# A change to a kernel

A Trainium2 kernel in raw Bass. Each change is traced through the code before it is run; then its result is given, and at the end why.

## The inputs

From the reference program:

~~~python
D_MODEL = 1024
BATCH = 1
SEQ = 1024
DEPTH = 2
DEC_BATCH = 8
DEC_SEQ = 1
PAST_LEN = 2048
PAGE_SIZE = 128
HEAD_DIM = 64
MIX_WIDTH = D_MODEL
N_HEADS = MIX_WIDTH // HEAD_DIM
H_A = N_HEADS // 2
H_B = N_HEADS - H_A
W_A = H_A * HEAD_DIM
W_B = H_B * HEAD_DIM
DILATED_PATTERNS = ((128, 1), (512, 4), (2048, 16))
WIN_MAX = max(w for w, _ in DILATED_PATTERNS)
BAND_BLOCK = 128
ROPE_THETA = 500000.0
ROT_DIM = HEAD_DIM // 4
MLSTM_CHUNK = 128
D_FF = 11 * D_MODEL // 4
CONV_W = 3
PLE_DIM = 256
RMS_EPS = 1e-6
NEG_INF = -1e30
IN_SPLITS = (W_A, 2 * W_A, 3 * W_A, 3 * W_A + W_B, 3 * W_A + 2 * W_B, 3 * W_A + 3 * W_B, 3 * W_A + 4 * W_B)
IN_COLS = 3 * W_A + 4 * W_B + 2 * H_B
kernel_name = 'dilated_mlstm_hybrid_step'
_drawn_inputs = setup_inputs
def setup_inputs(seed: int = 0) -> dict:
    key = jax.random.key(seed)
    ks = jax.random.split(key, 28)
    f32 = jnp.float32
    nrm = lambda k, shape, scale: jax.random.normal(k, shape, f32) * scale
    gain = lambda k, shape: 1.0 + 0.05 * jax.random.normal(k, shape, f32)
    w_buf = min(WIN_MAX, PAST_LEN)
    b_gates = jnp.concatenate([nrm(ks[10], (DEPTH, H_B), 0.1),
                               3.0 + 2.0 * jax.random.uniform(ks[11], (DEPTH, H_B), f32)], axis=-1)
    return {
        'x_prompt': nrm(ks[0], (BATCH, SEQ, D_MODEL), 1.0),
        'x_sample': nrm(ks[1], (DEC_BATCH, DEC_SEQ, D_MODEL), 1.0),
        'cache_win_k': nrm(ks[2], (DEPTH, DEC_BATCH, w_buf, H_A, HEAD_DIM), 1.0),
        'cache_win_v': nrm(ks[3], (DEPTH, DEC_BATCH, w_buf, H_A, HEAD_DIM), 1.0),
        'state_C': nrm(ks[4], (DEPTH, DEC_BATCH, H_B, HEAD_DIM, HEAD_DIM), 0.1),
        'state_n': nrm(ks[5], (DEPTH, DEC_BATCH, H_B, HEAD_DIM), 0.5),
        'state_m': nrm(ks[6], (DEPTH, DEC_BATCH, H_B), 0.5),
        'state_conv': nrm(ks[7], (DEPTH, DEC_BATCH, CONV_W - 1, D_FF), 1.0),
        'p_prompt': nrm(ks[8], (DEPTH, BATCH, SEQ, PLE_DIM), 1.0),
        'p_sample': nrm(ks[9], (DEPTH, DEC_BATCH, DEC_SEQ, PLE_DIM), 1.0),
        'norm_mix': gain(ks[12], (DEPTH, D_MODEL)),
        'w_in': nrm(ks[13], (DEPTH, D_MODEL, IN_COLS), D_MODEL ** -0.5),
        'q_norm': gain(ks[14], (DEPTH, HEAD_DIM)),
        'k_norm': gain(ks[15], (DEPTH, HEAD_DIM)),
        'b_gates': b_gates,
        'out_norm_a': gain(ks[16], (DEPTH, W_A)),
        'out_norm_b': gain(ks[17], (DEPTH, W_B)),
        'w_out': nrm(ks[18], (DEPTH, MIX_WIDTH, D_MODEL), MIX_WIDTH ** -0.5),
        'norm_ffn': gain(ks[19], (DEPTH, D_MODEL)),
        'w_up': nrm(ks[20], (DEPTH, D_MODEL, 2 * D_FF), D_MODEL ** -0.5),
        'conv_w': nrm(ks[21], (DEPTH, CONV_W, D_FF), CONV_W ** -0.5),
        'conv_b': nrm(ks[22], (DEPTH, D_FF), 0.02),
        'w_down': nrm(ks[23], (DEPTH, D_FF, D_MODEL), D_FF ** -0.5),
        'norm_ple': gain(ks[24], (DEPTH, D_MODEL)),
        'w_ple_gate': nrm(ks[25], (DEPTH, D_MODEL, D_MODEL), D_MODEL ** -0.5),
        'w_ple_proj': nrm(ks[26], (DEPTH, PLE_DIM, D_MODEL), PLE_DIM ** -0.5),
    }
def setup_inputs(seed=0):
    import zlib
    import numpy as np
    out = dict(_drawn_inputs(seed))
    spreads = {}
    factors = {'conv_b': 3.434, 'norm_ple': 4.709}
    for name, (base, spread) in spreads.items():
        noise = np.random.default_rng([zlib.crc32(name.encode()), seed]).standard_normal(out[name].shape)
        drawn = base * np.exp(spread * noise) if base else spread * noise
        out[name] = __import__('jax').numpy.asarray(drawn.astype(out[name].dtype))
    for name, factor in factors.items():
        out[name] = (out[name] * factor).astype(out[name].dtype)
    return out
~~~

## The kernel

This version passes the check below. Parts that the changes do not touch are left out, as marked.

~~~python
from contextlib import ExitStack
import math
import numpy as np
import concourse.bass as bass
from concourse import mybir
F32 = mybir.dt.float32
F32R = mybir.dt.float32r
I32 = mybir.dt.int32
ALU = mybir.AluOpType
ACT = mybir.ActivationFunctionType
AX = mybir.AxisListType
P = 128
# ... lines 13 to 16 left out
NB = 8
TOK = SEQ + NB
NT = SEQ // P
CH = TOK // 3
PAST = 2048
HD = 64
NH = 8
WA = NH * HD
PAIRS = NH // 2
# ... lines 26 to 29 left out
CW = 3
PLE = 256
EPS = 1e-6
SCALE = HD ** -0.5
# ... lines 34 to 41 left out
NVEC = 2 * NB + CW + 1
# ... lines 43 to 135 left out
        return i - 1 if t in (0, 2, 3, 4) else i
    return i if (p, t) == (PAIRS + 1, 0) else i - 1
ROUND = {3: (0, 0), 4: (0, 1), 5: (1, 0), 7: (1, 1)}
# ... lines 139 to 145 stand in the diff
    w_hi=NBLK, w_split=NBLK * PIECES, gemm_done=GEMM_ALL, vec_in=32, x_spilled=64, x_back0=16, x_back1=16, ygain_in=16, gout_in=32,
    split_hi=72, split_lo=72, sq_ready=72, sq_used=72, ss_ready=7, rstd_done=6, root_first=6, rcol_done=1,
    tile_first=6, tile_summed=6, gz_abs=1, gz_ln=1, lf_done=1, gates_read=9, z_done=72, qk_norm=12, qk_ssq=12, qk_rs=12, turned=40, q_evac=20, k_evac=20,
    s_ready=32, s_masked=64, p_done=64, t0_ready=64, t1_ready=32, pt0=64, pt1=32, o_ready=32, oc_done=32, ob_ready=32, o_read=32,
    o_exp=4, ysq_done=32, yb_done=32, ya_rs=1, ya_done=8, pz_set=1, yb_stored0=64, yb_stored1=112, z_stored0=384, z_stored1=384, gr_ready=1, rows_done=1, iw_done=4, gc_ready=1,
    uc_done=1, em_done=1, mg_stored=48, r_in=48, ib_ready=4, rb_ready=8, rm_done=8, d_done=64,
    yr_sum=2, yr_first=2, a_ready=32, sc_done=32, ws_done=32, n_ready=32, n_read=32, u_ready=32, c_upd=36, ct_ready=4, ct_done=4,
    c_stored=192, zb_in=48, mz_in=208, mo_in=16, kq_used=24, st_ready=1, sp_max=1, sp_exp=1, pj_ready=1, pj_back=1, pj_done=1,
    k_in0=192, k_in1=192, v_in0=96, v_in1=96, v_in2=96, v_in3=96, q_in0=64, q_in1=64, v_used=24, so_done=1,
    sc_exp_in=1, sc_exp=1, sa_done=1, sa_stored=16, mem_done=1, mh_stored=32, cst_in=16, cs_out=16, cst_out=32,
    ys_in=48, yt_ready=9, yn_done=9, yh_done=18, yl_done=18, yst_in0=32, yst_in1=32, yst_in2=32, yst_in3=32, wo_done=24,
    gate_read=66, conv_1=66, gelu_done=66, y_val=66, y_hi=66, y_lo=66, dn_read=264, p_in=32, pt_ready=9,
    pt_hi=9, pt_lo=9, pg_sc=24, pg_sig=24, ple_done=24, tl_ready=3, tl_done=3, tl_stored=96, cs_copied=16,
)
# ... lines 160 to 163 left out
def since(l):
    def at(sem, v):
        return sem, l * PER[sem.name] - FIRST.get(sem.name, 0) + v
    return at
class Steps:
    def __init__(self, eng, step):
        self.eng, self.step, self.n = eng, step, {}
    def __call__(self, ins, sem=None, wait=True):
        sem = self.step if sem is None else sem
        key = sem.name
        self.n[key] = self.n.get(key, 0) + 1
# ... lines 175 to 177 left out
def build(nc, A, O):
    with ExitStack() as ctx:
# ... lines 180 to 183 left out
        def shared(name, shape, before, stack=ctx):
# ... lines 185 to 188 left out
        lo, lof = shared("lo", [P, KT, TOK], "vectors")
# ... lines 190 to 192 left out
        ident = sb("ident", [P, P])
# ... lines 194 to 214 left out
        kvb = sb("kvb", [P, 4, WA], F32, mid)
# ... lines 216 to 240 left out
        mh = sb("mh", [P, 2, HD // 2], F32, mid)
# ... lines 242 to 256 left out
        ps = ctx.enter_context(nc.psum_tensor("ps", [P, 8, 512], F32))
# ... lines 258 to 260 left out
        Zd = nc.dram_tensor("z_scratch", [7, NB, WA], F32).ap()
# ... lines 262 to 269 left out
        act_step, dve_step = sem("act_step"), sem("dve_step")
# ... lines 271 to 279 left out
        z_done, qk_norm, qk_ssq, qk_rs, turned, q_evac, k_evac = [sem(n) for n in (
            "z_done", "qk_norm", "qk_ssq", "qk_rs", "turned", "q_evac", "k_evac")]
# ... lines 282 to 293 left out
        a_ready, sc_done, ws_done, n_ready, n_read, u_ready, c_upd, ct_ready, ct_done, c_stored = [sem(n) for n in (
            "a_ready", "sc_done", "ws_done", "n_ready", "n_read", "u_ready", "c_upd", "ct_ready", "ct_done", "c_stored")]
        zb_in, mz_in, mo_in = sem("zb_in"), sem("mz_in"), sem("mo_in")
        kq_used, st_ready, sp_max, sp_exp, pj_ready, pj_back, pj_done = [sem(n) for n in (
            "kq_used", "st_ready", "sp_max", "sp_exp", "pj_ready", "pj_back", "pj_done")]
# ... lines 299 to 313 left out
        ctx.enter_context(nc.allow_non_contiguous_dma(reason="small vectors"))
# ... lines 315 to 352 left out
        sums = stages[3]
        def cs_rows(l, r, n):
            return early[32 * l + r:32 * l + r + n, 0:DFF]
# ... lines 356 to 366 stand in the diff
            if s >= 16:
                return lof[:, 4096 + (s - 16) * WA:4096 + (s - 15) * WA].rearrange("p (k n) -> p k n", k=4)
            return hif.rearrange("p (k n) -> p k n", k=KT)[:, 4 * (s % 2):4 * (s % 2) + 4, tok(s // 2)]
        def y_stage(t):
            if t < 2:
                return kvb[:, 2 * t:2 * t + 2, :].rearrange("p a c -> p (a c)")
# ... lines 373 to 377 left out
        def one_hot(h, n, g=0):
            return ident[32 * g:32 * g + NH, 32 * g + h:32 * g + h + 1].to_broadcast([NH, n])
# ... lines 380 to 382 left out
        def _(sp):
# ... lines 384 to 392 left out
            sp.dma_start(ident[:, :], A["c_ident"]).then_inc(ident_in, 16)
# ... lines 394 to 426 left out
            for l in range(DEPTH):
# ... lines 428 to 440 left out
                def store_pair(p):
                    z, h2, first = p % 2, p % PAIRS, 0 if p < PAIRS else 3
                    cols = slice(h2 * P, h2 * P + P)
                    if p < PAIRS:
                        sp.wait_ge(*at(qk_norm, 3 * (p + 1)))
                    sp.wait_ge(*at(z_done, (NT + 1) * (p + 1)))
                    for c in range(2):
                        sp.dma_start(Zd[first + c, :, cols], zt[0:NB, z, NT, c * P:(c + 1) * P]).then_inc(z_stored[z], 16)
                    vv = zt[0:NB, z, NT, VO:OG].rearrange("p (e d) -> p e d", e=2)[:, :, 0:HD]
                    sp.dma_start(Zd[first + 2, :, cols].rearrange("b (e d) -> b e d", e=2), vv).then_inc(z_stored[z], 16)
                    if p < PAIRS:
# ... lines 452 to 454 left out
                        for e in range(2):
                            a = VO + e * (HD + 1)
                            sp.dma_start(vo[:, :, 2 * h2 + e, :], zt[:, z, 0:NT, a:a + HD]).then_inc(z_stored[z], 16)
# ... lines 458 to 460 left out
                        sp.dma_start(vs[:, 2 * h2:2 * h2 + 2, :], vv).then_inc(z_stored[z], 16)
                def store_memory(q):
                    sp.wait_ge(*at(ct_done, q + 1))
                    cp = O["C_p"][l].rearrange("z h v k -> v (z h) k")
                    sp.dma_start(cp[:, 2 * q:2 * q + 2, :], cT[:, :].rearrange("v (h k) -> v h k", h=2)).then_inc(c_stored, 16)
                    npv = O["n_p"][l].rearrange("z h k -> (z h k)").rearrange("(q a) -> q a", a=1)
                    for e in range(2):
                        a = e * (HD + 1) + HD
                        sp.dma_start(npv[q * P + e * HD:q * P + (e + 1) * HD, :], Cst2[e * HD:(e + 1) * HD, q % 2, a:a + 1]).then_inc(c_stored, 16)
                def load_keys(i):
                    b, r = divmod(i, 3)
                    if i >= 2:
                        sp.wait_ge(*at(kq_used, i - 1))
                    if r == 0:
                        sp.dma_start(kvb[:, 2 + b % 2, :], Zd[0, b:b + 1, :].to_broadcast([P, WA])).then_inc(q_in[b % 2], 16)
                    sp.dma_start(kvb[:, i % 2, :], cached("cache_win_k", b, r)).then_inc(k_in[i % 2], 16)
# ... lines 477 to 483 left out
                def load_strips(t):
                    sp.wait_ge(*at(gemm_done, GEMM_IN + (NT + 1) * (2 * PAIRS - 1) + t + 1))
                    load_values(2 * t)
                    load_values(2 * t + 1)
# ... lines 488 to 509 left out
                for p in range(PAIRS, 2 * PAIRS - 1):
                    h2 = p % PAIRS
                    if p == PAIRS:
                        for z in range(2):
                            sp.wait_ge(*at(z_stored[z], stored_value(PAIRS - 2 + z)))
                        load_keys(0)
                        load_keys(1)
                        sp.wait_ge(*at(rows_done, 1))
                        for g in range(1, 4):
                            sp.dma_start(rowr[32 * g:32 * g + NH, :], rowr[0:NH, :]).then_inc(r_in, 16)
                        sp.dma_start(Gd[0], gz[0:NB, NT, 0:NH]).then_inc(mg_stored, 16)
# ... lines 521 to 531 stand in the diff
                            for j in range(2):
                                sp.dma_start(mg[x:P:2, j:j + 1], Gd[j].rearrange("b h -> (b h)").rearrange("(q a) -> q a", a=1)).then_inc(mz_in, 16)
                            sp.dma_start(mg[x:P:2, 2:3], A["state_m"][l].rearrange("b h -> (b h)").rearrange("(q a) -> q a", a=1)).then_inc(mz_in, 16)
                            sp.dma_start(mn[x:P:2, :], A["state_n"][l].rearrange("b h k -> (b h) k")).then_inc(mz_in, 16)
# ... lines 536 to 538 left out
                    sp.wait_ge(*at(o_exp, h2 + 1))
                    sp.dma_start(Zd[6, :, h2 * P:h2 * P + P], zt[0:NB, p % 2, NT, OG:ZW]).then_inc(z_stored[p % 2], 16)
                    sp.wait_ge(*at(yb_done, NT * (h2 + 1)))
                    yv = Yd[0:SEQ, p * P:p * P + P].rearrange("(t p) c -> p t c", p=P)
                    sp.dma_start(yv, yb[:, :, :]).then_inc(yb_stored[1], 16)
                    store_memory(h2)
                last = 2 * PAIRS - 1
# ... lines 546 to 553 stand in the diff
                sp.dma_start(mz[:, 2 * HD:2 * HD + 32], Zd[5].rearrange("b (r d) -> (b r) d", d=32)).then_inc(mz_in, 16)
                sp.dma_start(lof[:, 0:2048], A["state_C"][l].rearrange("b h (x v) k -> (b h x) (v k)", x=2)).then_inc(cst_in, 16)
                load_pair(2 * PAIRS + 1)
                for i in range(16, 19):
                    load_values(i)
                sp.wait_ge(*at(rb_ready, 2 * PAIRS))
# ... lines 560 to 565 stand in the diff
                sp.dma_start(Zd[6, :, WA - P:WA], zt[0:NB, last % 2, NT, OG:ZW]).then_inc(z_stored[last % 2], 16)
                sp.wait_ge(*at(z_stored[1], stored_value(last)))
                sp.dma_start(mz[:, 2 * HD + 32:3 * HD], Zd[6].rearrange("b (r d) -> (b r) d", d=32)).then_inc(mo_in, 16)
# ... lines 569 to 573 left out
                sp.dma_start(O["C_s"][l].rearrange("b h (x v) k -> (b h x) (v k)", x=2), lof[:, 0:2048]).then_inc(cs_out, 16)
# ... lines 575 to 579 left out
                sp.dma_start(Hd.rearrange("b (r d) -> (b r) d", d=32), mh[:, 0, :]).then_inc(mh_stored, 16)
                sp.dma_start(Sd[1].rearrange("b (r d) -> (b r) d", d=32), mh[:, 1, :]).then_inc(mh_stored, 16)
# ... lines 582 to 638 left out
            sp.wait_ge(c_stored, DEPTH * PER["c_stored"])
# ... lines 640 to 688 left out
        def _(pe):
# ... lines 690 to 712 left out
            def turn_x(t):
# ... lines 714 to 719 left out
                for k in range(KT):
                    mm = nc.tensor.transpose(ps[:, 2 * (t % 2) + k // 4, (k % 4) * m:(k % 4 + 1) * m],
                                             stages[s][0:m, k * P:(k + 1) * P], ident[0:m, 0:m])
                mm.then_inc(x_turned, 1)
            def turn_vectors():
# ... lines 725 to 727 left out
                for l in range(DEPTH):
                    for f in range(FT):
                        mm = nc.tensor.transpose(ps[:, l, f * NVEC:(f + 1) * NVEC], cs_rows(l, 0, NVEC)[:, f * P:(f + 1) * P],
                                                 ident[32 * l:32 * l + NVEC, 32 * l:32 * l + NVEC])
                mm.then_inc(vectors_turned, 1)
            pe.wait_ge(ident_in, 16)
            for t in range(5):
                turn_x(t)
                if t == 1:
                    n = DEPTH * 3 * KT
                    pe.wait_ge(gst_in, 16 * 3 * DEPTH)
                    nc.tensor.transpose(ps[:, 6, 0:n], gst_rows(0, n), ident[0:n, 0:n]).then_inc(vectors_turned, 1)
            pe.wait_ge(const_set, 7)
            pe.wait_ge(vectors_set, 1)
            for l in range(DEPTH):
                at = since(l)
                B = l * NBLK
                def products(p, first, last):
                    width = in_width(p)
                    for n in range(first, last):
                        t, k = divmod(n, KT)
                        i = p * (NT + 1) + t
                        if k == 0 and p:
                            if 1 <= p <= PAIRS and t == 1:
                                pe.wait_ge(*at(pt1, far(NU * (p - 1))))
                            else:
                                pe.wait_ge(*at(z_done, z_before(p, t)))
                        elif k == 0 and t >= 5:
                            pe.wait_ge(*at(z_done, t - 4 if t == 5 else t - 3))
                        elif k == 0 and t == 4:
# ... lines 758 to 776 left out
                def turn_third(p, x, j):
# ... lines 778 to 783 left out
                    for i, t in enumerate(range(NT)[third(x)]):
                        mm = nc.tensor.transpose(ps[:, 6, i * P:(i + 1) * P], zt[:, p % 2, t, j * P:(j + 1) * P], ident[:, :])
                    mm.then_inc(turned, 1)
                def turn_qk(p):
                    pe.wait_ge(*at(z_done, (NT + 1) * p + NT))
                    for half in range(2):
                        for j in range(2):
                            if half == 1 and j == 1:
                                pe.wait_ge(*at(q_evac, turned_value(p, 0)))
                            for x in range(4):
                                mm = nc.tensor.transpose(ps[:, ((5, 0), (1, 5))[half][j], x * P:(x + 1) * P],
                                                         zt[:, p % 2, 4 * half + x, j * P:(j + 1) * P], ident[:, :])
# ... lines 796 to 809 left out
                def turn_p(p, u):
# ... lines 811 to 813 left out
                    for half in range(qb // 4 + 1):
# ... lines 815 to 818 left out
                        for kb in range(4 * half, min(qb + 1, 4 * half + 4)):
                            a = (g % 2) * SEQ + kb * P
                            mm = nc.tensor.transpose(ps[:, 4 + half, (kb % 4) * P:(kb % 4 + 1) * P], att[:, a:a + P], ident[:, :])
# ... lines 822 to 835 left out
                def turn_back(p, qb):
                    pe.wait_ge(*at(oc_done, NT * p + qb + 1))
                    nc.tensor.transpose(ps[:, 6, P:2 * P], oa[:, :], ident[:, :]).then_inc(ob_ready, 1)
                pe.wait_ge(*at(tl_done, 0))
                for t in range(NT):
# ... lines 841 to 844 left out
                    elif l == 0 and t == 3:
                        turn_vectors()
                    elif t == 1:
# ... lines 848 to 850 left out
                pe.wait_ge(*at(z_done, 6))
# ... lines 852 to 856 left out
                pe.wait_ge(*at(z_done, NT))
                scores(0, 0)
                pe.wait_ge(*at(k_evac, 1))
                for p in range(PAIRS):
                    for u in range(NU):
# ... lines 862 to 864 left out
                        elif e and p + 1 < PAIRS:
# ... lines 866 to 897 left out
                def gate_rows():
                    for j in range(4):
                        for x in range(4):
                            t = 4 * (j % 2) + x
                            mm = nc.tensor.transpose(ps[0:NH, j, x * P:(x + 1) * P],
                                                     gz[:, t, (j // 2) * NH:(j // 2 + 1) * NH], ident[:, :])
                    mm.then_inc(gr_ready, 1)
                def gate_columns():
                    pe.wait_ge(*at(rows_done, 1))
                    for c in range(NT):
                        nc.tensor.transpose(ps[:, 4, c * NH:(c + 1) * NH], att[0:NH, c * P:(c + 1) * P],
                                            ident[0:NH, 0:NH])
                        mm = nc.tensor.transpose(ps[:, 4, 64 + c * NH:64 + (c + 1) * NH],
                                                 att[0:NH, 3 * SEQ + c * P:3 * SEQ + (c + 1) * P], ident[0:NH, 0:NH])
# ... lines 912 to 916 left out
                def turn_y(t):
# ... lines 918 to 925 left out
                    for k in range(KT):
                        mm = nc.tensor.transpose(ps[:, y_bank(t) + k // 4, (k % 4) * m:(k % 4 + 1) * m],
                                                 y_stage(t)[0:m, k * P:(k + 1) * P], ident[0:m, 0:m])
                    mm.then_inc(yt_ready, 1)
                for q in range(PAIRS):
# ... lines 931 to 935 left out
                    def kq(c):
# ... lines 937 to 939 left out
                            r = slice(HD * e, HD * e + HD)
                            mm = nc.tensor.matmul(ps[:, e, 0:P], kT[r, c * P:(c + 1) * P],
                                                  qT[r, c * P:(c + 1) * P], start=True, stop=True)
# ... lines 943 to 955 stand in the diff
                            nc.tensor.matmul(ps[0:HD, 6, :].rearrange("p (k n) -> p k n", k=4), pZ[:, a:a + HD], value_place(i), start=(i == 0), stop=(i == 23)).then_inc(v_used, 1)
                    if q == 0:
# ... lines 958 to 962 left out
                        pe.wait_ge(*at(em_done, 1))
                    else:
# ... lines 965 to 975 stand in the diff
                    pe.wait_ge(*at(n_read, NT * q))
                    for e in range(2):
# ... lines 978 to 994 left out
                    for c in range(NT):
# ... lines 996 to 1002 left out
                                              zt[:, p % 2, c, VO:OG], start=True, stop=True)
                        mm.then_inc(u_ready, 1)
# ... lines 1005 to 1011 stand in the diff
                        for e in range(2):
                            zc = VO + e * (HD + 1)
# ... lines 1014 to 1019 left out
                        nc.tensor.matmul(ps[:, 3 + c % 2, 0:2 * (HD + 1)], att[:, 2 * SEQ + c * P:2 * SEQ + (c + 1) * P],
                                         Cst, start=False, stop=True).then_inc(n_ready, 1)
# ... lines 1022 to 1027 stand in the diff
                        turn_y(1)
                    pe.wait_ge(*at(c_upd, 9 * (q + 1)))
                    for e in range(2):
                        mm = nc.tensor.transpose(ps[0:HD, turned_bank(q), e * P:(e + 1) * P], Cst[:, e * (HD + 1):e * (HD + 1) + HD], ident[:, :])
                    mm.then_inc(ct_ready, 1)
                pe.wait_ge(*at(n_read, NT * PAIRS))
                def turn_embedding(t):
# ... lines 1035 to 1041 left out
                    for k in range(2):
                        mm = nc.tensor.transpose(ps[:, t % 2, k * m:(k + 1) * m], src[:, k * P:(k + 1) * P], ident[0:m, 0:m])
# ... lines 1044 to 1046 left out
                for c in range(3):
# ... lines 1048 to 1050 left out
                    for o in range(KT):
# ... lines 1052 to 1056 left out
                        elif j >= 3:
# ... lines 1058 to 1124 left out
                def turn_tail(g):
# ... lines 1126 to 1129 left out
                    for f in range(8 * g, min(8 * g + 8, FT)):
                        mm = nc.tensor.transpose(ps[0:2 + NB, 6 + (f % 8) // 4, (f % 4) * P:(f % 4 + 1) * P],
                                                 tail[:, f, :], ident[:, :])
                    mm.then_inc(tl_ready, 1)
                pe.wait_ge(*at(y_val, 6 * FG))
                for j in range(24):
# ... lines 1136 to 1142 left out
                    elif j == 2:
# ... lines 1144 to 1162 left out
            for t in range(NT + 1):
# ... lines 1164 to 1167 left out
                for k in range(KT):
                    mm = nc.tensor.transpose(ps[0:m, 2 * (t % 2) + k // 4, (k % 4) * P:(k % 4 + 1) * P], X[:, k, tok(t)], ident[:, :])
                mm.then_inc(x_turned, 1)
        @block.scalar
        def _(act):
            do = Steps(act, act_step)
            def scale_block(g, first, last):
# ... lines 1175 to 1177 left out
                for k in range(first, last):
                    w = raw[:, s, k * 256:(k + 1) * 256]
                    do(nc.scalar.activation(w, w, ACT.Identity, scale=gout[:, k:k + 1]), wait=(k + 1 == last))
# ... lines 1181 to 1197 left out
            def row_root(at, i, c):
                act.wait_ge(*at(ss_ready, 3 * i + c - 1))
                y = acc[:, col(c)]
                do(nc.scalar.activation(y, ps[:, sum_bank(i, c), 0:CH], ACT.Ln, scale=1.0 / D, bias=eps[:, :]))
                do(nc.scalar.activation(y, y, ACT.Exp, scale=-0.5), root_first)
            def square_sum(t):
                do(nc.scalar.activation(acc[:, 0:D], stages[t][:, :], ACT.Square, accum_out=yrs[:, t:t + 1]), x_sum_a)
            def high(l, i, c, k):
                n = (3 * l + i) * KT + k
                do(nc.scalar.activation(hi[:, k, col(c)], X[:, k, col(c)], ACT.Identity, scale=gains[:, n:n + 1]), split_hi, wait=False)
# ... lines 1208 to 1226 left out
            for l in range(DEPTH):
                at = since(l)
                B = l * NBLK
                def z_evac(p, t):
# ... lines 1231 to 1244 left out
                    do(nc.scalar.activation(zt[0:m, z, t, 0:2 * P], src[:, 0:2 * P], ACT.Identity, scale=r), wait=False)
                    if p >= PAIRS:
                        do(nc.scalar.activation(zt[0:m, z, t, OG:ZW], src[:, 3 * P:4 * P], ACT.Identity, scale=r), wait=False)
                    v = zt[0:m, z, t, VO:OG].rearrange("p (e d) -> p e d", e=2)[:, :, 0:HD]
                    do(nc.scalar.activation(v, src[:, 2 * P:3 * P].rearrange("p (e d) -> p e d", e=2), ACT.Identity, scale=r), z_done)
# ... lines 1250 to 1257 left out
                def thin_scale(p):
                    z, r = p % 2, rcol[0:NB, NT:NT + 1]
                    act.wait_ge(*at(tile_summed, THIN.index(p) + 1))
                    if p >= PAIRS:
                        og = zt[0:NB, z, NT, OG:ZW]
                        do(nc.scalar.activation(og, og, ACT.Identity, scale=r), wait=False)
                    qk = zt[0:NB, z, NT, 0:2 * P]
                    do(nc.scalar.activation(qk, qk, ACT.Identity, scale=r), wait=False)
                    v = zt[0:NB, z, NT, VO:OG].rearrange("p (e d) -> p e d", e=2)[:, :, 0:HD]
                    do(nc.scalar.activation(v, v, ACT.Identity, scale=r), z_done)
# ... lines 1268 to 1279 left out
                def probabilities(p, u):
# ... lines 1281 to 1284 left out
                    do(nc.scalar.activation(s, s, ACT.Exp, scale=SCALE, bias=nm[:, g % 2:g % 2 + 1],
                                             accum_out=dsum[:, g // 2 % 3, g % 2:g % 2 + 1]), p_done, wait=False)
# ... lines 1287 to 1297 left out
                def head_root(p, x):
                    hc = slice(12 * x, 12 * x + 12)
                    act.wait_ge(*at(qk_ssq, 3 * p + x + 1))
                    do(nc.scalar.activation(qs36[:, 1, hc], qs36[:, 0, hc], ACT.Ln, scale=1.0 / HD, bias=eps[:, :]))
                    do(nc.scalar.activation(qs36[:, 1, hc], qs36[:, 1, hc], ACT.Exp, scale=-0.5), qk_rs, wait=False)
# ... lines 1303 to 1311 left out
                for t in range(NT + 1):
# ... lines 1313 to 1317 left out
                    elif t == NT - 1:
# ... lines 1319 to 1321 left out
                for p in range(PAIRS):
                    for u in range(NU):
# ... lines 1324 to 1335 left out
                        elif p + 1 < PAIRS:
# ... lines 1337 to 1345 left out
                        if p == 0 and u == 9:
                            act.wait_ge(*at(gz_abs, 1))
                            do(nc.scalar.activation(gt[:, :, :], gt[:, :, :], ACT.Exp, scale=-1.0))
                            do(nc.scalar.activation(gt[:, :, :], gt[:, :, :], ACT.Ln, bias=one1[:, :]), gz_ln)
                def output_gates(p):
                    act.wait_ge(*at(z_done, (NT + 1) * (p + 1)))
                    own = [zt[:, p % 2, 0:NT, OG:ZW], zt[0:NB, p % 2, NT, OG:ZW]]
                    for og in own:
                        do(nc.scalar.activation(og, og, ACT.Exp, scale=-1.0), wait=(og is own[1]))
                    for og in own:
                        do(nc.scalar.activation(og, og, ACT.Ln, bias=one1[0:og.shape[0], :]), wait=(og is own[1]))
                    for og in own:
                        do(nc.scalar.activation(og, og, ACT.Exp, scale=-1.0), o_exp if og is own[1] else None, wait=False)
                def output_squares(q, c):
                    act.wait_ge(*at(n_read, NT * q + c + 1))
                    do(nc.scalar.activation(oa[:, :], yb[:, c, :], ACT.Square, accum_out=ysq[:, q, c:c + 1]), ysq_done)
                def y_root_first(n, first, end):
                    own = slice(NT + 1 + first, NT + 1 + end)
                    act.wait_ge(*at(yr_sum, n))
                    do(nc.scalar.activation(yrs[:, own], ssq[:, own], ACT.Ln, scale=1.0 / WA, bias=eps[:, :]))
                    do(nc.scalar.activation(yrs[:, own], yrs[:, own], ACT.Exp, scale=-0.5), yr_first)
                def y_first(t):
# ... lines 1368 to 1370 left out
                    do(nc.scalar.activation(y, y, ACT.Identity, scale=yrs[:, t:t + 1]), ya_done, wait=False)
                for q in range(PAIRS):
# ... lines 1373 to 1381 left out
                    if q == 0:
# ... lines 1383 to 1385 left out
                        do(nc.scalar.activation(em[:, :, :], ps[:, 4, 64:128].rearrange("p (c h) -> p c h", c=NT), ACT.Exp, scale=-1.0), em_done)
# ... lines 1387 to 1393 left out
                    for c in range(NT):
                        do(nc.scalar.activation(att[:, 2 * SEQ + c * P:2 * SEQ + (c + 1) * P], ps[:, 3 + c // 4, (c % 4) * P:(c % 4 + 1) * P],
                                                ACT.Exp, bias=mpb[:, q, c:c + 1]), iw_done if c == NT - 1 else None, wait=False)
                    next_tiles(done[1], done[2])
                    for c in range(NT):
                        if c % 4 == 0:
                            act.wait_ge(*at(rm_done, 2 * q + c // 4 + 1))
                        for e in range(2):
                            d = att[:, e * SEQ + c * P:e * SEQ + (c + 1) * P]
                            h = 2 * q + e
# ... lines 1404 to 1411 stand in the diff
                        if c == 3 and q + 1 < PAIRS:
                            output_gates(p)
# ... lines 1414 to 1419 stand in the diff
                            scale_block(n + c // 4, 0, KT // 2)
                        elif q == 2 and c in (2, 5):
# ... lines 1422 to 1428 stand in the diff
                            scale_block(n + c // 5, 0, KT)
                        elif q + 1 == PAIRS and c == 4:
                            round_block(n, True)
                        elif q + 1 == PAIRS and c == 6:
# ... lines 1433 to 1436 left out
                        elif q + 1 == PAIRS and c == 7:
# ... lines 1438 to 1459 left out
                for c in range(3):
                    for o in range(KT):
# ... lines 1462 to 1472 left out
                        if c == 1:
                            if o == 0:
                                act.wait_ge(*at(c_stored, 48 * PAIRS))
# ... lines 1476 to 1561 left out
        def _(dve):
# ... lines 1563 to 1595 left out
            def row_square(t):
# ... lines 1597 to 1599 left out
                do(v.tensor_tensor_reduce(out=sums[0:rows(t), :], in0=x, in1=x, scale=1.0, scalar=0.0, op0=ALU.mult, op1=ALU.add,
                                          accum_out=yrs[0:rows(t), t:t + 1]), x_sum_v)
# ... lines 1602 to 1621 left out
            for l in range(DEPTH):
# ... lines 1623 to 1625 left out
                def norm_squares(p, x):
                    w = slice(3 * x, 3 * x + 3)
                    dve.wait_ge(*at(z_done, (NT + 1) * p + 3 * x + 3))
# ... lines 1629 to 1675 left out
                for t in range(NT + 1):
# ... lines 1677 to 1682 left out
                    elif t == NT - 1:
# ... lines 1684 to 1711 left out
                def masked(p, u):
# ... lines 1713 to 1722 left out
                    do(v.tensor_tensor_reduce(out=s, in0=src, in1=mask[:, SEQ - n:SEQ], scale=1.0, scalar=-3e38,
                                              op0=ALU.add, op1=ALU.max, accum_out=mx[:, e:e + 1]))
                    do(v.tensor_scalar(nm[:, g % 2:g % 2 + 1], mx[:, e:e + 1], -SCALE, None, ALU.mult), s_masked, wait=False)
# ... lines 1726 to 1745 left out
                for p in range(PAIRS):
                    for u in range(NU):
                        if u + 1 < NU:
                            masked(p, u + 1)
                        elif p + 1 < PAIRS:
# ... lines 1751 to 1770 left out
                        elif p == 0 and u == 12:
                            dve.wait_ge(*at(gz_ln, 1))
                            do(v.tensor_tensor(out=f, in0=f, in1=gt[:, :, :], op=ALU.subtract), lf_done)
                        elif u == 14:
                            y_squares(p, rowr[:, :], slice(0, 4))
# ... lines 1776 to 1788 stand in the diff
                    dve.wait_ge(*at(sp_exp, 1))
                    do(v.reciprocal(small[:, 12:13], small[:, 11:12]))
                    do(v.tensor_scalar(sm, sm, small[:, 12:13], None, ALU.mult), pj_ready)
                    do(v.tensor_scalar(sv[:, 0, :], zb[:, 2, :], sm[:, 384:385], None, ALU.mult))
                def sample_turned():
                    dve.wait_ge(*at(pj_back, 1))
                    dve.wait_ge(*at(pz_set, 1))
                    for r in range(3):
                        src = ps[:, 7, r * HD:(r + 1) * HD].rearrange("p (b h) -> p b h", b=NB)
                        own = lof[:, 5632 + r * WA:5632 + r * WA + NB * (HD + NH)].rearrange("p (b x) -> p b x", b=NB)[:, :, 0:NH]
                        do(v.tensor_copy(own, src), pj_done if r == 2 else None, wait=False)
# ... lines 1800 to 1802 left out
                def memory_gates():
                    dve.wait_ge(*at(mz_in, 208))
                    do(v.tensor_tensor(out=mg[:, 5:6], in0=lf_, in1=m0_, op=ALU.add))
                    do(v.tensor_tensor(out=m1_, in0=mg[:, 5:6], in1=ig_, op=ALU.max))
                    do(v.tensor_tensor(out=mg[:, 7:8], in0=mg[:, 5:6], in1=m1_, op=ALU.subtract))
                    do(v.tensor_tensor(out=mg[:, 8:9], in0=ig_, in1=m1_, op=ALU.subtract))
                    do(v.tensor_scalar(mg[:, 9:10], m1_, -1.0, None, ALU.mult), sc_exp_in)
                    do(v.tensor_scalar(mk, mk, SCALE, None, ALU.mult))
                    do(v.tensor_tensor(out=mt[:, :], in0=mq, in1=mk, op=ALU.mult))
                    do(v.tensor_reduce(out=mg[:, 12:13], in_=mt[:, :], axis=AX.X, op=ALU.add))
                    do(v.tensor_tensor(out=mt[:, :], in0=mq, in1=mn[:, :], op=ALU.mult))
                    do(v.tensor_reduce(out=mg[:, 13:14], in_=mt[:, :], axis=AX.X, op=ALU.add))
                def memory_keys():
                    dve.wait_ge(*at(sc_exp, 1))
                    do(v.tensor_tensor(out=mg[:, 12:13], in0=mg[:, 12:13], in1=ws_, op=ALU.mult))
                    do(v.scalar_tensor_tensor(out=mg[:, 13:14], in0=mg[:, 13:14], scalar=iw_, in1=mg[:, 12:13], op0=ALU.mult, op1=ALU.add))
                    do(v.scalar_tensor_tensor(out=mg[:, 14:15], in0=mg[:, 13:14], scalar=-1.0, in1=em_, op0=ALU.mult, op1=ALU.max))
                    do(v.tensor_tensor(out=mg[:, 13:14], in0=mg[:, 13:14], in1=mg[:, 14:15], op=ALU.max))
                    do(v.reciprocal(mg[:, 13:14], mg[:, 13:14]))
# ... lines 1822 to 1832 stand in the diff
                    do(v.tensor_scalar(mk, mk, ws_, None, ALU.mult))
                    do(v.scalar_tensor_tensor(out=mn[:, :], in0=mn[:, :], scalar=iw_, in1=mk, op0=ALU.mult, op1=ALU.add))
                    do(v.tensor_tensor(out=Ct, in0=mv.unsqueeze(2).to_broadcast([P, 32, HD]), in1=mk.unsqueeze(1).to_broadcast([P, 32, HD]), op=ALU.mult))
                    do(v.scalar_tensor_tensor(out=Cs, in0=Cs, scalar=iw_, in1=Ct, op0=ALU.mult, op1=ALU.add), mem_done)
# ... lines 1837 to 1859 left out
                for q in range(PAIRS):
# ... lines 1861 to 1891 left out
                    def queries_scaled():
# ... lines 1893 to 1897 left out
                        if q > 1:
                            dve.wait_ge(*at(c_stored, 48 * (q - 1)))
# ... lines 1900 to 1902 left out
                    def prepare(c):
# ... lines 1904 to 1910 left out
                        do(v.scalar_tensor_tensor(out=ws, in0=kz, scalar=SCALE, in1=dmat[:, :, c, P - 1:P].to_broadcast([P, 2, HD]),
# ... lines 1912 to 1914 left out
                        do(v.scalar_tensor_tensor(out=scs, in0=ps[:, 0:2, 0:P], scalar=SCALE,
# ... lines 1916 to 1933 left out
                    def store_turned():
                        if q:
                            dve.wait_ge(*at(c_stored, 48 * q))
# ... lines 1937 to 1939 left out
                    def sample_keys(i):
                        b, r = divmod(i, 3)
                        dve.wait_ge(*at(k_in[i % 2], 16 * (i // 2 + 1)))
                        dve.wait_ge(*at(q_in[b % 2], 16 * (b // 2 + 1)))
                        kv = kvb[:, i % 2, :]
                        do(v.tensor_tensor(out=kv, in0=kv, in1=kvb[:, 2 + b % 2, :], op=ALU.mult))
                        do(v.tensor_reduce(out=sall[:, r, b, :], in_=kv.rearrange("p (h d) -> p h d", h=NH), axis=AX.X, op=ALU.add), kq_used)
                    prepare(0)
                    queries_scaled()
                    dve.wait_ge(*at(yb_stored[0], 16 * PAIRS))
                    dve.wait_ge(*at(yb_stored[1], 16 * p))
                    for c in range(NT):
                        if last and c + 1 < NT:
# ... lines 1953 to 1958 stand in the diff
                                tile_sum(p + 1)
# ... lines 1960 to 1980 stand in the diff
                                normalise(t)
                    if last:
# ... lines 1983 to 2056 left out
                def up_step(i, n):
# ... lines 2058 to 2060 left out
                    bias = cvec[:, l, f, 2 * NB + CW:NVEC]
# ... lines 2062 to 2071 left out
                    do(v.tensor_scalar(y, w[:, 2:CH + 2], tap[2], bias, ALU.mult, ALU.add))
# ... lines 2073 to 2176 left out
def constants():
    f = np.float32
    ident = np.eye(P, dtype=f)
    dist = np.arange(P)[:, None] + (NT - 1) * P - np.arange(SEQ)[None, :]
    count = sum(((dist >= 0) & (dist % d == 0) & (dist <= w)).astype(int) for w, d in DIL)
    mask = np.where(count > 0, np.log(np.maximum(count, 1)) / SCALE, NEG).astype(f)
# ... lines 2183 to 2189 left out
    return {"c_heads": heads, "c_ident": ident, "c_mask": mask, "c_causal": causal, "c_rope": rope}
# ... lines 2191 to 2214 left out
~~~

## The check

Each version is built for the chip and then run in the instruction-level simulator with its race detector on. The run must end, and the outputs must be finite and agree with the reference within bounds. A version can fail by a data race, a semaphore race, a deadlock, NaN or inf, wrong values, a read of memory that it has not written, or a refusal by the build. The simulator fills memory that was never written with NaN and refuses most reads of bytes that still belong to an earlier tile.

## Change 1, to the kernel above

~~~diff
--- before.py
+++ after.py
@@ -139,7 +139,10 @@
 def y_bank(t):
     return 2 if t % 2 or t == NT else 0
 EARLY = 26
-STRIPS = {2: (0, 1, 2), 3: (3,), 4: (4,), 5: (5,), 7: (6, 7)}
+KEYS = (0, 1, 3, 4, 6, 7, 9, 10, 12)
+def keys_of(q, c):
+    return range(12 * q + KEYS[c], 12 * q + KEYS[c + 1]) if q < 2 else ()
+VALUES = (0, 3, 6, 10, 14, 18, 21, 24, 24)
 def tiles(first, last):
     return [t for t in range(NT + 1) if first < KT * (t + 1) <= last]
 PER = dict(
@@ -356,11 +359,11 @@
         def gst_rows(a, n=KT):
             return early[a:a + n, DFF:DFF + P]
         Cs, Ct = [lof[:, j * 2048:(j + 1) * 2048].rearrange("p (v k) -> p v k", k=HD) for j in (0, 1)]
-        sm = lof[0:HD, 7168:7168 + 385]
+        sm = kvb[0:HD, 0, 0:385]
         pZ = lof[:, 5632:5632 + 3 * WA]
         sown = kT[0:HD, 0:WA].rearrange("p (h d) -> p h d", h=NH)
-        zb = lof[0:HD, 7760:7760 + 3 * HD].rearrange("p (s d) -> p s d", s=3)
-        small = lof[0:HD, 7960:7960 + 16]
+        zb = kvb[0:HD, 1, 0:3 * HD].rearrange("p (s d) -> p s d", s=3)
+        small = kvb[0:HD, 2, 0:16]
         sall = att[:, 3840:3840 + 3 * HD].rearrange("p (r b h) -> p r b h", r=3, b=NB)
         def value_place(i):
             s = i % 19
@@ -521,11 +524,15 @@
                         sp.dma_start(Gd[1], gz[0:NB, NT, NH:2 * NH]).then_inc(mg_stored, 16)
                         m_row = att[0:NH, 3 * SEQ + SEQ - 1:4 * SEQ]
                         sp.dma_start(O["m_p"][l].rearrange("z h -> h z"), m_row).then_inc(mg_stored, 16)
-                    for i in range(max(2, NT * h2), NT * (h2 + 1)):
-                        load_keys(i)
-                        if h2 == PAIRS - 2:
-                            for t in STRIPS.get(i - NT * h2, ()):
-                                load_strips(t)
+                    if h2 < 2:
+                        for i in range(max(2, 12 * h2), 12 * (h2 + 1)):
+                            load_keys(i)
+                    else:
+                        sp.wait_ge(*at(kq_used, 3 * NB))
+                        for j in range(3):
+                            sp.dma_start(zb[:, j, :], Zd[j].rearrange("b (h d) -> (b h) d", d=HD)).then_inc(zb_in, 16)
+                        for t in range(NT):
+                            load_strips(t)
                     if h2 == 1:
                         sp.wait_ge(*at(mg_stored, 48))
                         for x in range(2):
@@ -546,8 +553,6 @@
                 sp.wait_ge(*at(gemm_done, GEMM_OUT))
                 sp.wait_ge(*at(z_stored[0], stored_value(last - 1)))
                 sp.wait_ge(*at(z_stored[1], stored_value(last - 2) + 48))
-                for j in range(3):
-                    sp.dma_start(zb[:, j, :], Zd[j].rearrange("b (h d) -> (b h) d", d=HD)).then_inc(zb_in, 16)
                 for x in range(2):
                     for j in range(2):
                         sp.dma_start(mz[x:P:2, j * HD:(j + 1) * HD], Zd[3 + j].rearrange("b (h d) -> (b h) d", d=HD)).then_inc(mz_in, 16)
@@ -560,6 +565,8 @@
                 sp.dma_start(heads[:, :], A["c_heads"]).then_inc(ygain_in, 16)
                 sp.wait_ge(*at(yb_stored[0], 16 * PAIRS))
                 sp.wait_ge(*at(yb_stored[1], 16 * last))
+                sp.wait_ge(*at(pj_back, 1))
+                sp.wait_ge(*at(pj_done, 1))
                 for t in range(3):
                     load_y(t)
                 sp.wait_ge(*at(o_exp, PAIRS))
@@ -943,13 +950,14 @@
                         mm.then_inc(a_ready, 1)
                     def sample_turn():
                         pe.wait_ge(*at(pj_ready, 1))
+                        pe.wait_ge(*at(z_done, 2 * PAIRS * (NT + 1)))
                         for r in range(3):
                             mm = nc.tensor.transpose(ps[:, 7, r * HD:(r + 1) * HD], sm[:, r * P:(r + 1) * P], ident[0:HD, 0:HD])
                         mm.then_inc(pj_back, 1)
                     def sample_values(c):
-                        if c == 3:
+                        if c == 0:
                             pe.wait_ge(*at(pj_done, 1))
-                        for i in range(*((0, 5, 10, 18, 24, 24)[c - 3:c - 1])) if c >= 3 else ():
+                        for i in range(VALUES[c], VALUES[c + 1]):
                             b, r = divmod(i, 3)
                             a = r * WA + b * HD
                             pe.wait_ge(*at(v_in[i // 6], 96))
@@ -965,11 +973,6 @@
                         next_products(0, 6)
                         pe.wait_ge(*at(c_upd, 9 * q))
                     turn_qk(p)
-                    if q + 1 == PAIRS:
-                        pe.wait_ge(*at(kq_used, 3 * NB))
-                        for r in range(3):
-                            mm = nc.tensor.transpose(ps[0:HD, 6, r * P:(r + 1) * P], sall[:, r, :, :].rearrange("p b h -> p (b h)"), ident[:, :])
-                        mm.then_inc(st_ready, 1)
                     done = (6, 10, 14) if q else (EARLY, EARLY + 2, EARLY + 4)
                     next_products(done[0], done[1])
                     pe.wait_ge(*at(r_in, 48))
@@ -1005,7 +1008,7 @@
                         pe.wait_ge(*at(sc_done, g + 1))
                         if q + 1 == PAIRS and c + 1 < NT:
                             kq(c + 1)
-                        if q + 1 == PAIRS and c == 2:
+                        if q + 1 == PAIRS and c == 0:
                             sample_turn()
                         if c >= 2:
                             pe.wait_ge(*at(n_read, g - 1))
@@ -1022,6 +1025,11 @@
                         if q + 1 == PAIRS:
                             sample_values(c)
                         elif c + 1 < NT:
+                            if q + 2 == PAIRS and c == 0:
+                                pe.wait_ge(*at(kq_used, 3 * NB))
+                                for r in range(3):
+                                    mm = nc.tensor.transpose(ps[0:HD, 0, (r + 1) * P:(r + 2) * P], sall[:, r, :, :].rearrange("p b h -> p (b h)"), ident[:, :])
+                                mm.then_inc(st_ready, 1)
                             kq(c + 1)
                     if q + 1 == PAIRS:
                         pe.wait_ge(*at(n_read, NT * PAIRS - 1))
@@ -1404,8 +1412,6 @@
                             do(nc.scalar.activation(d, d, ACT.Exp, bias=uc[:, c, h:h + 1]), d_done, wait=False)
                     next_tiles(done[2], ahead_b(q, 0))
                     if q + 1 == PAIRS:
-                        act.wait_ge(*at(sp_max, 1))
-                        do(nc.scalar.activation(sm, sm, ACT.Exp, scale=SCALE, bias=small[:, 10:11], accum_out=small[:, 11:12]), sp_exp)
                         output_gates(p)
                     for c in range(NT):
                         next_tiles(ahead_b(q, c), ahead_b(q, c + 1))
@@ -1414,6 +1420,9 @@
                         if c:
                             output_squares(q, c - 1)
                         n = B + 2 * (p + 2)
+                        if q + 2 == PAIRS and c == 2:
+                            act.wait_ge(*at(sp_max, 1))
+                            do(nc.scalar.activation(sm, sm, ACT.Exp, scale=SCALE, bias=small[:, 10:11], accum_out=small[:, 11:12]), sp_exp)
                         if q < 2 and c == 2:
                             round_pair(p + 2)
                         elif q == 2 and c in (1, 4):
@@ -1422,7 +1431,7 @@
                             scale_block(n + c // 5, KT // 2, KT)
                         elif q == 2 and c in (3, 6):
                             round_block(n + c // 6, True)
-                        if q + 1 == PAIRS and c == 2:
+                        if q + 1 == PAIRS and c == 1:
                             act.wait_ge(*at(sc_exp_in, 1))
                             do(nc.scalar.activation(mg[:, 7:10], mg[:, 7:10], ACT.Exp), sc_exp)
                         elif q + 1 == PAIRS and c in (3, 5):
@@ -1776,13 +1785,14 @@
                 outputs_copied(PAIRS - 1, NT - 1)
                 outputs(PAIRS - 1, NT - 1)
                 y_squares(PAIRS - 1, rowr[:, :], slice(4, NT))
+                def sample_scores():
+                    dve.wait_ge(*at(st_ready, 1))
+                    do(v.tensor_copy(sm[:, 0:384], ps[0:HD, 0, P:P + 384]))
                 def sample_max():
                     dve.wait_ge(*at(zb_in, 48))
                     do(v.tensor_tensor(out=sv[:, 0, :], in0=zb[:, 0, :], in1=zb[:, 1, :], op=ALU.mult))
                     do(v.tensor_reduce(out=small[:, 4:5], in_=sv[:, 0, :], axis=AX.X, op=ALU.add))
                     do(v.tensor_scalar(sm[:, 384:385], small[:, 4:5], float(np.log(3.0) / SCALE), None, ALU.add))
-                    dve.wait_ge(*at(st_ready, 1))
-                    do(v.tensor_copy(sm[:, 0:384], ps[0:HD, 6, 0:384]))
                     do(v.tensor_reduce(out=small[:, 4:5], in_=sm, axis=AX.X, op=ALU.max))
                     do(v.tensor_scalar(small[:, 10:11], small[:, 4:5], -SCALE, None, ALU.mult), sp_max)
                 def sample_weights():
@@ -1822,11 +1832,13 @@
                     dve.wait_ge(*at(cst_in, 16))
                     do(v.tensor_tensor(out=Ct, in0=Cs, in1=mq.unsqueeze(1).to_broadcast([P, 32, HD]), op=ALU.mult))
                 def memory_output():
-                    h, y = mh[:, 0, :], mh[:, 1, :]
+                    h = mh[:, 0, :]
                     do(v.tensor_reduce(out=h, in_=Ct, axis=AX.X, op=ALU.add))
                     do(v.tensor_scalar(h, h, iw_, None, ALU.mult))
                     do(v.scalar_tensor_tensor(out=h, in0=mv, scalar=mg[:, 12:13], in1=h, op0=ALU.mult, op1=ALU.add))
                     do(v.tensor_scalar(h, h, mg[:, 13:14], None, ALU.mult))
+                def memory_gated():
+                    h, y = mh[:, 0, :], mh[:, 1, :]
                     dve.wait_ge(*at(mo_in, 16))
                     do(v.tensor_tensor(out=y, in0=h, in1=mo, op=ALU.mult))
                 def memory_update():
@@ -1953,6 +1965,8 @@
                             prepare(c + 1)
                         finish(c)
                         if not last:
+                            if q + 2 == PAIRS and c == 0:
+                                sample_scores()
                             if c + 1 < NT:
                                 prepare(c + 1)
                             else:
@@ -1960,21 +1974,25 @@
                                 store_turned()
                             if q == 0 and c == 1:
                                 rsqrt(yrs[:, 0:NT], yt2[:, 0:NT], ssq[:, 0:NT], WA, ya_rs)
-                            sample_keys(NT * q + c)
+                            for i in keys_of(q, c):
+                                sample_keys(i)
+                            if q + 2 == PAIRS and c == 1:
+                                sample_max()
+                            elif q + 2 == PAIRS and c == 3:
+                                sample_weights()
                         elif c == 0:
-                            sample_max()
+                            sample_turned()
                         elif c == 1:
-                            sample_weights()
+                            memory_gates()
                         elif c == 2:
-                            sample_turned()
-                            memory_gates()
+                            memory_keys()
                         elif c == 3:
-                            memory_keys()
+                            memory_output()
                         elif c == 4:
-                            memory_output()
+                            memory_update()
                         elif c == 5:
                             y_sums(0, 5)
-                            memory_update()
+                            memory_gated()
                         elif c == 6:
                             y_root(1, 0, 5)
                             for t in range(3):
~~~

### Trace

1. The diff, hunk by hunk.
- Hunk 1: `STRIPS` goes; `KEYS`, `keys_of`, `VALUES` arrive.
- Hunk 2: `sm`, `zb`, `small` move from `lof` to `kvb` slots 0, 1, 2, partitions 0..63.
- Hunk 3 (SP): 12 key loads at h2 = 0 and 1; at h2 = 2 a wait on `kq_used` 24, the `zb` loads, strips t = 0..7.
- Hunk 4: the old `zb` loads are removed.
- Hunk 5: `pj_back` and `pj_done` waits before `load_y`.
- Hunk 6 (PE): `sample_turn` waits `z_done` 72; `sample_values` starts at c = 0.
- Hunk 7: the `sall` transposes into bank 6 are removed.
- Hunk 8: `sample_turn` moves to q = 3, c = 0.
- Hunk 9: the `sall` transposes write `ps[0:HD, 0, 128:512]` at q = 2, c = 0.
- Hunks 10 to 12 (ACT): the `sm` Exp moves to q = 2, c = 2; the `mg` Exp to q = 3, c = 1.
- Hunks 13 to 16 (DVE): `sample_scores` is new, `memory_gated` is split off, the calls are rescheduled.

2. Key counts. `keys_of(0, c)`: c = 0 gives 0; c = 1 gives 1, 2; c = 7 gives 10, 11. q = 1 gives 12..23. That is 24 calls, `kq_used=24`. SP loads 0, 1, then 2..11, then 12..23. `load_keys(i)` waits `kq_used` i − 1, the release of key i − 2 in the same slot. SP then waits `yb_done` 8 at h2 = 0; all twelve loads come before it and DVE needs no key above 11 in q = 0. No cycle.

3. Query slot. `load_keys(3b)` writes slot `2 + b % 2` after `kq_used` 3b − 1; query b − 2 was last used by key 3b − 4. Closed.

4. Value counts. `VALUES` gives 0..2, 3..5, 6..9, 10..13, 14..17, 18..20, 21..23, then nothing: 24 matmuls, `v_used=24`, `start` at i = 0 and `stop` at i = 23 in order. Strips 0..7 load values 0..15, as before. `load_strips(7)` waits `gemm_done` `GEMM_IN + 63 + 8`, the products of the last pair that PE issues during q = 2; these need nothing later from SP in the printed lines.

5. `kvb` reuse for `zb`. Slot 1 held key 23. The DMA follows `sp.wait_ge(*at(kq_used, 3 * NB))`, raised by the reduce of key 23. `Zd[0..2]` were stored by pairs 0..3 and waited at `p == PAIRS` through `z_stored`. Closed. Shape (64, 64) per j into 192 of 512 columns fits.

6. `sm` and `small`. `sample_scores` writes `sm[:, 0:384]` after `st_ready`, which follows `kq_used` 24, so slot 0 (key 22) is free. `sample_max` at c = 1 writes column 384, then reduces `sm`: all 385 columns are written first. `small` in slot 2 held query 6, last read by key 20 on DVE. ACT's Exp waits `sp_max`; `sample_weights` waits `sp_exp`. Cycle question: ACT at q = 2, c = 2 has earlier waited `n_read` 17 (`output_squares(2, 0)`), raised by `finish(0)`; DVE reaches `sample_max` after `finish(1)` and `prepare(2)`, which need Exp work that ACT issued before the c loop. No cycle is visible.

7. `zb_in` against SP's position. SP reaches h2 = 2 after `yb_done` 16 and `store_memory(1)`, both products of q = 1. DVE waits `zb_in` 48 at q = 2, c = 1. Satisfiable.

8. Later `kvb` use. `y_stage(0)` and `y_stage(1)` cover slots 0..3. PE's read of `sm` ends at `pj_back`. DVE's read of `zb[:, 2, :]` and `sm[:, 384:385]` closes `sample_weights` at q = 2, and `pj_done` is raised by DVE later at q = 3. Both waits stand before `load_y`. In the next layer `load_keys(0)` comes long after. Closed.

9. Bank 0, new writer. PE order at q = 2, c = 0: wait `sc_done` 17, ..., the `n_ready` matmul, the three transposes, then `kq(1)`. `sc_done` g + 1 belongs to `prepare(0)`, which reads `ps[:, 0:2, 0:P]`, so the earlier reader has finished. The columns 128..512 fit the bank, float32 in and out, legal. Whether products also use bank 0 inside the c loop is decided in lines left out.

10. Bank 0, new reader against the next writer. After `mm.then_inc(st_ready, 1)` PE issues `kq(1)`, whose matmul writes `ps[:, e, 0:P]` with e = 0: bank 0, all four quadrants. DVE runs `finish(0)`, then `sample_scores`: wait `st_ready`, copy `ps[0:HD, 0, P:P + 384]`, quadrants 0 and 1 of bank 0. What orders the copy against `kq(1)`? The copy raises only `dve_step`, which PE is not shown to wait on. `st_ready` fires at the last transpose, before the `kq(1)` matmuls. `a_ready` for `kq(1)` is waited in `prepare(1)`, which stands after `sample_scores`. So neither side waits for the other in the printed lines.

11. Could the head of `kq` close it? Lines 937 to 939 are left out. But any wait there is unchanged, and the first DVE increments after `sample_scores` are those of `prepare(1)`, whose `sc_done` needs `a_ready` from `kq(1)` itself; `ws_done` at line 1911 may come before that wait, and a wait of `kq(c + 1)` on it is not printed. Could `finish(0)` order it the other way? It waits `n_ready` 17, raised before the transposes, so it says nothing about `kq(1)`. The bytes are disjoint (columns 0..127 against 128..511), yet the Trainium skill, "PSUM — Partial Sum Buffer", states that two engines on one bank and quadrant at once collide even at disjoint columns, and that the guard is by bank and quadrant. The pair is unordered, and in time the copy is released just as `kq(1)` starts. The `start=True` of `kq(1)` clears bits only, so values would survive without a collision.

12. Bank 7. `sample_turn` waits `z_done` 72, so ACT's evacuations are done; `sample_turned` waits `pj_back`; PE then waits `pj_done` at the end of c = 0. DVE reaches it after `prepare(1)` and `finish(0)`; `kq(1)` and `n_ready` are issued before PE's wait. No cycle. The removed block's wait on `kq_used` moved with it.

13. Bank 6 from c = 0 of q = 3. The accumulation now opens earlier; the old transposes occupied bank 6 right after `turn_qk`, earlier still, so the bank was free then. `turned_bank` is left out.

14. `lof` timing. `sample_turned` writes 5632..7231, `Ct` (2048..4095) and `Cs` are touched one step earlier; the waits `mz_in` 208, `cst_in`, `sc_exp`, `mo_in` remain in their functions. `memory_update` now precedes `memory_gated`: it alters `mk`, `mn`, `Ct`, `Cs`, while `memory_gated` reads `h` and `mo` only. The `mz_in` and `cst_in` loads stand before SP's new waits. Closed. The guard of `lof` against the last products rests on DVE's `pj_back` wait, on SP's `gemm_done` wait and, for Pool's write behind `pz_set`, on Pool lines left out.

15. Weighing. Counts, slots and `kvb` reuse close. The one open place is step 10: the DVE copy from bank 0 against PE's `kq(1)` write to bank 0 at q = 2, c = 0 of layer 0, with no printed semaphore either way. A detector working by bytes alone, or a wait in the omitted head of `kq`, would let it pass. The forecast is a data race reported as a PSUM bank conflict.

Verdict before the run: it fails with a data race (chance of passing: 36 in 100).

### Result

The version failed with a data race.

~~~text
PsumBankConflict: PSUM bank conflict (core 0): DVE READ(ps) and the earlier PE WRITE(ps) both use PSUM bank 0, partitions 0-31, and nothing orders them: the earlier instruction is PE instruction #2669 and engine DVE is only synchronized with PE instructions through #2668.
Prior Instruction I-6613 :  PE Matmult wait:S[sc_done]>=17 out=[dt.float32@ps_set:[[4096, 128], [1, 128]]] in=[dt.float32@rstd_set+128:[[1032, 64], [1, 128]], dt.float32@kT_set+128:[[1024, 64], [1, 128]]] start_tensor_calc=True stop_tensor_calc=True tile_size=(64, 128) tile_position=(0, 0) 
Current Instruction I-29954 : DVE TensorCopy wait:S[st_ready]>=1 out=[dt.float32@kvb_set:[[2048, 64], [1, 384]]] in=[dt.float32@ps_set+128:[[4096, 64], [1, 384]]]  update:S[dve_step]++1
~~~

## Trying a fix

Step 10 found it: Matmult #2669 is `kq(1)`, behind the last transpose #2668 that `st_ready` covers, while `sample_scores` reads bank 0. The transposes must follow `kq(1)`, so that `st_ready` covers both and PE's wait for `sc_done` 18 holds back `kq(2)`.

~~~diff
--- before.py
+++ after.py
@@ -1026,4 +1026,5 @@
                             sample_values(c)
                         elif c + 1 < NT:
+                            kq(c + 1)
                             if q + 2 == PAIRS and c == 0:
                                 pe.wait_ge(*at(kq_used, 3 * NB))
@@ -1031,5 +1032,4 @@
                                     mm = nc.tensor.transpose(ps[0:HD, 0, (r + 1) * P:(r + 2) * P], sall[:, r, :, :].rearrange("p b h -> p (b h)"), ident[:, :])
                                 mm.then_inc(st_ready, 1)
-                            kq(c + 1)
                     if q + 1 == PAIRS:
                         pe.wait_ge(*at(n_read, NT * PAIRS - 1))
~~~

DVE copies bank 0 only after `kq(1)` and the transposes. `prepare(1)` reads the bank after that copy and raises `sc_done` 18, which PE awaits before `kq(2)`. The columns are disjoint, so the products of `kq(1)` survive, and no count changes. The remaining risk is a second fault in the rescheduled last pair, such as a `v_in` or `mz_in` wait that depends on left-out SP lines. A pass is likelier than not. Chance of passing: 74 in 100.

The patched version passed the check.

The run confirms the order: the copy follows both PE writers, and the check reports no second fault, though the patched version was not run on a chip. The patch cures the fault with no added semaphore and keeps every part of the change. It gives up only the place of the transposes ahead of `kq(1)`; no other printed place needs mending. The order was not the only cure: a wait of PE before `kq(1)` on a count that the copy raises would also order the pair. The feared `v_in` or `mz_in` fault, a guess at left-out SP lines, did not appear.

## Why change 1 failed

The columns are disjoint, 0..127 against 128..511, but the Trainium skill, "PSUM — Partial Sum Buffer", states that two engines on one bank and quadrant collide even so. Before change 1 the copy read bank 6, which `kq` does not write. A chip is exposed too: when the two overlap, that page reports error 1004 and wrong read data.

The trace in hindsight. Step 10 decided it, naming both instructions and the missing order; step 11 supplied the bank and quadrant rule. Step 14 has two slips. The slice in `sample_turned` runs to column 7231, yet `[:, :, 0:NH]` keeps 8 of every 72 columns, so the last column written is 7167, the end of `pZ`. The `mo_in` wait did not stay in its function either: it moved with its multiply from `memory_output` into `memory_gated`. Neither slip touches the verdict. Step 11 left open a wait in the unprinted head of `kq`; the message settles that doubt: it says that nothing orders the two, the wait that it prints on the matmul is `sc_done>=17`, and for two engines in PSUM, as here, the checker works by bank and quadrant, not by bytes. Steps 4, 9, 13 and 14 also leaned on left-out lines; the patched version keeps those places, apart from issuing the bank 0 transposes after `kq(1)`, and the checker found nothing there.

To carry over. When a result is moved into spare columns of a PSUM bank that TensorE also writes, check that each matmul into that bank and quadrant either stands before the ready signal or waits, directly or through another engine, on a semaphore raised once the read is done; a ready signal from PE orders only what PE issued before it.
